# A change to a kernel

A Trainium2 kernel in Tile. Each change is traced through the code before it is run; then its result is given, and at the end why.

## The inputs

From the reference program:

~~~python
D_MODEL = 2048
BATCH = 1
SEQ = 256
DEPTH = 1
N_DIFF_HEADS = 8
DIFF_QK_DIM = 64
DIFF_V_DIM = 2 * DIFF_QK_DIM
N_DSA_HEADS = 8
DSA_HEAD_DIM = 128
N_IDX_HEADS = 16
IDX_DIM = 64
INDEX_TOPK = 256
D_FF = ((8 * D_MODEL // 3 + 255) // 256) * 256
ROPE_THETA = 500000.0
ROPE_FRACTION = 4
Q_BLOCK = 128
ADA_CHUNKS = 6
RMS_EPS = 1e-6
DIFF_Q = N_DIFF_HEADS * 2 * DIFF_QK_DIM
DIFF_K = N_DIFF_HEADS * 2 * DIFF_QK_DIM
DIFF_V = N_DIFF_HEADS * DIFF_V_DIM
DSA_Q = N_DSA_HEADS * DSA_HEAD_DIM
DSA_K = DSA_HEAD_DIM
DSA_V = DSA_HEAD_DIM
IDX_Q = N_IDX_HEADS * IDX_DIM
IDX_K = IDX_DIM
IDX_W = N_IDX_HEADS
PROJ_SIZES = (DIFF_Q, DIFF_K, DIFF_V, DSA_Q, DSA_K, DSA_V, IDX_Q, IDX_K, IDX_W)
PROJ_TOTAL = sum(PROJ_SIZES)
MIX_WIDTH = DIFF_V + N_DSA_HEADS * DSA_HEAD_DIM
kernel_name = "hybrid_diffattn_dsa_swiglu_adaln"
_drawn_inputs = setup_inputs
def setup_inputs(seed: int = 0) -> dict:
    key = jax.random.key(seed)
    ks = jax.random.split(key, 20)
    f32 = jnp.float32
    def nrm(k, shape, scale):
        return jax.random.normal(k, shape, f32) * scale
    def gain(k, shape):
        return 1.0 + 0.05 * jax.random.normal(k, shape, f32)
    x = jax.random.normal(ks[0], (BATCH, SEQ, D_MODEL), f32)
    c = jax.random.normal(ks[1], (BATCH, D_MODEL), f32)
    offset = jax.random.randint(ks[2], (BATCH, 1), 0, 1024, dtype=jnp.int32)
    positions = (jnp.arange(SEQ, dtype=jnp.int32)[None, :] + offset).astype(jnp.int32)
    return {
        "x": x,
        "c": c,
        "positions": positions,
        "w_ada": nrm(ks[3], (DEPTH, D_MODEL, ADA_CHUNKS * D_MODEL), 0.5 * D_MODEL ** -0.5),
        "b_ada": nrm(ks[4], (DEPTH, ADA_CHUNKS * D_MODEL), 0.02),
        "g_attn_pre": gain(ks[5], (DEPTH, D_MODEL)),
        "g_attn_post": gain(ks[6], (DEPTH, D_MODEL)),
        "g_ffn_pre": gain(ks[7], (DEPTH, D_MODEL)),
        "g_ffn_post": gain(ks[8], (DEPTH, D_MODEL)),
        "w_in": nrm(ks[9], (DEPTH, D_MODEL, PROJ_TOTAL), D_MODEL ** -0.5),
        "lambda_q1": nrm(ks[10], (DEPTH, DIFF_QK_DIM), 0.1),
        "lambda_k1": nrm(ks[11], (DEPTH, DIFF_QK_DIM), 0.1),
        "lambda_q2": nrm(ks[12], (DEPTH, DIFF_QK_DIM), 0.1),
        "lambda_k2": nrm(ks[13], (DEPTH, DIFF_QK_DIM), 0.1),
        "g_diff_sub": gain(ks[14], (DEPTH, DIFF_V_DIM)),
        "w_o": nrm(ks[15], (DEPTH, MIX_WIDTH, D_MODEL), MIX_WIDTH ** -0.5),
        "w_gate": nrm(ks[16], (DEPTH, D_MODEL, D_FF), D_MODEL ** -0.5),
        "w_up": nrm(ks[17], (DEPTH, D_MODEL, D_FF), D_MODEL ** -0.5),
        "w_down": nrm(ks[18], (DEPTH, D_FF, D_MODEL), D_FF ** -0.5),
    }
def setup_inputs(seed=0):
    import zlib
    import numpy as np
    out = dict(_drawn_inputs(seed))
    spreads = {}
    factors = {'g_attn_post': 3.584,
     'g_ffn_pre': 2.887,
     'g_ffn_post': 3.92,
     'lambda_q1': 8.0,
     'lambda_q2': 2.864,
     'g_diff_sub': 4.143}
    for name, (base, spread) in spreads.items():
        noise = np.random.default_rng([zlib.crc32(name.encode()), seed]).standard_normal(out[name].shape)
        drawn = base * np.exp(spread * noise) if base else spread * noise
        out[name] = __import__('jax').numpy.asarray(drawn.astype(out[name].dtype))
    for name, factor in factors.items():
        out[name] = (out[name] * factor).astype(out[name].dtype)
    return out
~~~

## The kernel

This version passes the check below.

~~~python
import math
from contextlib import ExitStack
import numpy as np
import concourse.bacc as _bacc
import concourse.bass as bass
import concourse.tile as tile
from concourse import mybir
from concourse.bass_utils import run_bass_kernel_spmd as _run
from concourse.masks import make_identity
from concourse._compat import with_exitstack
F32 = mybir.dt.float32
F32R = mybir.dt.float32r
I32 = mybir.dt.int32
BF16 = mybir.dt.bfloat16
AF = mybir.ActivationFunctionType
ALU = mybir.AluOpType
AX = mybir.AxisListType
PSUM = bass.MemoryType.PSUM
P = 128
S = 256
T = 2
D = 2048
KT = D // P
NPROJ = 5456
DFF = 5632
EPS = 1e-6
NEG = -(2.0 ** 100)
TOPK = min(256, S // 4)
C_DQ, C_DK, C_DV, C_SQ, C_SK, C_SV, C_IQ, C_IK, C_IW = (
    0, 1024, 2048, 3072, 4096, 4224, 4352, 5376, 5440)
LAM_INIT = 0.8 - 0.6 * math.exp(-0.3 * 0)
IDX_SCALE = (16 ** -0.5) * (64 ** -0.5)
INV_FREQ = [float(np.float32(500000.0 ** (-(2 * i) / 32.0))) for i in range(16)]
TWO_PI = 2.0 * math.pi
GROUPS = (1, 1, 2, 4, 8)
GA_DVE = (2, 3)
F_DVE = (2,)
A_DVE = ()
RATE = (1, 1, 1, 2)
ATT = 1
FRATE = 2
RAW = 5
WB = 3
AHEAD = 2
GF_EVERY = 2
NSPLIT = 2
NCOLS = 113
CW1 = 6.28125
CW2 = 0.0019350051879882812
CW3 = TWO_PI - CW1 - CW2
class Packed:
    def __init__(self, flat):
        self.flat, self.at, self.loads = flat, 0, []
    def take(self, k0, nk, c0, n):
        a, self.at = self.at, self.at + P * nk * n
        self.loads.append((a, k0, nk, c0, n))
        return self.flat[a:self.at].rearrange("(p k n) -> p k n", k=nk, n=n)
    def lay_out(self, w):
        o = np.empty(w.size, w.dtype)
        assert self.at == w.size
        for a, k0, nk, c0, n in self.loads:
            v = w[k0 * P:(k0 + nk) * P, c0:c0 + n].reshape(nk, P, n)
            o[a:a + P * nk * n] = v.transpose(1, 0, 2).reshape(-1)
        return o
@with_exitstack
def layer(ctx, tc, x, vecs, positions, w_ada, b_ada, g_attn_post, g_ffn_post, w_in, lambda_q1,
          lambda_k1, lambda_q2, lambda_k2, w_o, w_gate, w_up, w_down, out):
    nc = tc.nc
    PE, DVE, ACT, POOL, SP = nc.tensor, nc.vector, nc.scalar, nc.gpsimd, nc.sync
    uid = [0]
    def nm(s):
        uid[0] += 1
        return f"{s}{uid[0]}"
    const = ctx.enter_context(tc.tile_pool(name="const", bufs=1))
    wp = ctx.enter_context(tc.tile_pool(name="wp", bufs=1))
    big = ctx.enter_context(tc.tile_pool(name="big", bufs=1))
    mmp = ctx.enter_context(tc.tile_pool(name="mmp", bufs=4, space=PSUM))
    trp = ctx.enter_context(tc.tile_pool(name="trp", bufs=3, space=PSUM))
    adp = ctx.enter_context(tc.tile_pool(name="adp", bufs=1, space=PSUM))
    def mm_bank():
        return mmp.tile([P, 512], F32, tag="mm", name=nm("mm"))
    def tr_bank():
        return trp.tile([P, 512], F32, tag="tr", name=nm("tr"))
    def ct(shape, name, dt=F32):
        return const.tile(shape, dt, tag=name, name=name)
    ident = ct([P, P], "ident")
    make_identity(nc, ident)
    ones = ct([P, P], "ones")
    POOL.memset(ones, 1.0)
    nhalf = ct([P, 8], "nhalf")
    POOL.memset(nhalf, -0.5)
    M = ct([P, 384], "mask")
    POOL.memset(M, 0.0)
    for c0 in (0, 256):
        POOL.affine_select(out=M[:, c0:c0 + P], in_=M[:, c0:c0 + P], pattern=[[-1, P]],
                           compare_op=ALU.is_ge, fill=NEG, base=0, channel_multiplier=1)
    warm = ct([P, 1], "warm")
    ACT.activation(warm, nhalf[:, 0:1], AF.Silu)
    sel = ct([P, 2], "sel")
    for i in range(2):
        DVE.tensor_reduce(sel[:, i:i + 1], ident[:, i::32], axis=AX.X, op=ALU.add)
    cols = ct([P, NCOLS], "cols")
    SP.dma_start(cols, vecs)
    pos_i = ct([P, T], "pos_i", I32)
    ACT.dma_start(pos_i, positions[0].rearrange("(t p) -> p t", p=P))
    class Halves:
        def __init__(self, name, nk):
            self.parts = [big.tile([P, nk, S], F32R, tag=f"big{i}", name=nm(name)) for i in range(2)]
        def __getitem__(self, at):
            return self.parts[at[1]][(at[0],) + at[2:]]
    xs = big.tile([P, T, D], F32, tag="big0", name="xs")
    xT = big.tile([P, KT, S], F32, tag="big1", name="xT")
    xd = x[0].rearrange("(t p) d -> p t d", p=P)
    for t in range(T):
        SP.dma_start(xs[:, t], xd[:, t])
    gA, bA, gF, bF = cols[:, 16:32], cols[:, 32:64], cols[:, 64:80], cols[:, 80:112]
    csil = ct([P, KT], "csil")
    ACT.activation(csil, cols[:, 0:16], AF.Silu)
    c33 = ct([P, KT, 33], "c33")
    POOL.memset(c33, 0.0)
    DVE.tensor_copy(c33[:, :, 1], csil)
    def rstd(o, ss, n, width, eng=DVE):
        t_ = const.tile([P, n], F32, tag=f"rs{n}", name=nm("rs"), bufs=2)
        eng.tensor_scalar(t_, ss, 1.0 / width, EPS, op0=ALU.mult, op1=ALU.add)
        POOL.tensor_tensor(o, t_, nhalf[:, :n], op=ALU.pow)
    def wload(rows, k0, nk, c0, n, more=None):
        raw = wp.tile([P, 2048], F32, tag="raw", name=nm("raw"), bufs=RAW)
        rv = raw[:, :nk * n].rearrange("p (k n) -> p k n", n=n)
        SP.dma_start(rv, rows.take(k0, nk, c0, n))
        parts = {}
        for a in range(0, nk, 2):
            m = min(2, nk - a)
            step = min(n, 1024 // m)
            for b in range(0, n, step):
                w = min(step, n - b)
                if more is not None and a + m == nk:
                    hi = more.tile([P, 1024], F32R, tag="xhi", name=nm("xhi"))
                    lo = more.tile([P, 1024], F32R, tag="xlo", name=nm("xlo"))
                else:
                    hi = wp.tile([P, 1024], F32R, tag="whi", name=nm("whi"), bufs=WB)
                    lo = wp.tile([P, 1024], F32R, tag="wlo", name=nm("wlo"), bufs=WB)
                hv = hi[:, :m * w].rearrange("p (k n) -> p k n", n=w)
                lv = lo[:, :m * w].rearrange("p (k n) -> p k n", n=w)
                src = rv[:, a:a + m, b:b + w]
                ACT.activation(hv, src, AF.Copy)
                DVE.tensor_tensor(lv, src, hv.bitcast(F32), op=ALU.subtract)
                for i in range(m):
                    for q in range(0, w, 512):
                        e = min(q + 512, w)
                        parts[k0 + a + i, (b + q) // 512] = (hv[:, i, q:e], lv[:, i, q:e])
        return parts
    def mm3(ps, L, lk, t, whi, wlo, start, stop, pin=False):
        hi, lo = L[:, 0, lk, t * P:(t + 1) * P], L[:, 1, lk, t * P:(t + 1) * P]
        i = PE.matmul(ps, lhsT=hi, rhs=whi, start=start, stop=False)
        if pin:
            tc.keep_in_program_order(i)
        PE.matmul(ps, lhsT=hi, rhs=wlo, start=False, stop=False)
        PE.matmul(ps, lhsT=lo, rhs=whi, start=False, stop=stop)
    modA = ct([P, 2, KT], "modA")
    modF = ct([P, 2, KT], "modF")
    units, loaded, used, after = [], [0], [0], []
    def ada_block(col0s, n, on_pe, finish, brow=None):
        st = {}
        kk = 2048 // n
        nu = KT // kk
        nb = len(col0s)
        def new_acc(b):
            st["acc", b] = wp.tile([P, 512], F32, tag="aacc", name=nm("aacc"), bufs=2)
        def load(b, u):
            if u == 0 and brow is not None and (b == 0 or not on_pe):
                new_acc(b)
                if not on_pe:
                    POOL.memset(st["acc", b], 0.0)
                SP.dma_start(st["acc", b][0:1], brow)
            raw = wp.tile([P, 2048], F32, tag="raw", name=nm("raw"), bufs=RAW)
            st[b, u] = raw.rearrange("p (k n) -> p k n", n=n)
            SP.dma_start(st[b, u], w_ada.take(u * kk, kk, col0s[b], n))
        def use(b, u):
            if u == 0 and b == 0 and on_pe:
                st["ps"] = adp.tile([P, 512], F32, tag="ad", name=nm("ad"))
            if u == 0 and brow is None and not on_pe:
                new_acc(b)
            for i in range(kk):
                k = u * kk + i
                w = st[b, u][:, i, :]
                if on_pe:
                    j = k % 4
                    extra = brow is not None and j == 0
                    PE.matmul(st["ps"][32 * j:32 * j + 32, :n], lhsT=c33[:, k, 1 - b:33 - b], rhs=w,
                              start=(b == 0 and k < 4), stop=(b == nb - 1 and k >= 12 and not extra),
                              tile_position=(0, 32 * j))
                    continue
                acc = st["acc", b][:, :n]
                if k == 0 and brow is None:
                    DVE.tensor_scalar(acc, w, csil[:, 0:1], None, op0=ALU.mult)
                else:
                    DVE.scalar_tensor_tensor(acc, w, csil[:, k:k + 1], acc, op0=ALU.mult, op1=ALU.add)
            if u == nu - 1 and b == nb - 1:
                if on_pe:
                    if brow is None:
                        new_acc(0)
                    acc = st["acc", 0]
                    if brow is not None:
                        PE.matmul(st["ps"][0:32, :n], lhsT=ident[0:1, 0:32], rhs=acc[0:1, :n],
                                  start=False, stop=True, tile_position=(0, 0))
                    ACT.activation(acc[:, :n], st["ps"][:, :n], AF.Copy)
                    after.append(lambda: finish([acc]))
                else:
                    after.append(lambda: finish([st["acc", b] for b in range(nb)]))
        for b in range(nb):
            for u in range(nu):
                units.append((lambda b=b, u=u: load(b, u), lambda b=b, u=u: use(b, u)))
    def ada_loads():
        while loaded[0] < min(len(units), used[0] + AHEAD):
            units[loaded[0]][0]()
            loaded[0] += 1
    def ada_finish():
        while after:
            after.pop(0)()
    def ada_step(n=1):
        for _ in range(n):
            ada_finish()
            ada_loads()
            if used[0] < len(units):
                units[used[0]][1]()
                used[0] += 1
        ada_loads()
    def ada_until(n):
        if used[0] < n:
            ada_step(n - used[0])
        ada_finish()
    def ada_cols(dst, chunk, bcol, g, col, n, on_pe):
        m, k0 = n // P, col // P
        def finish(accs):
            ps = tr_bank()
            for i in range(m):
                if len(accs) == 1:
                    PE.matmul(ps[:, 2 * i:2 * i + 2], lhsT=accs[0][:, i * P:(i + 1) * P], rhs=sel,
                              start=True, stop=True)
                else:
                    for b in range(2):
                        PE.matmul(ps[:, 2 * i + b:2 * i + b + 1], lhsT=accs[b][:, i * P:(i + 1) * P],
                                  rhs=ones[:, 0:1], start=True, stop=True)
            d = dst[:, :, k0:k0 + m]
            DVE.tensor_tensor(d, ps[:, :2 * m].rearrange("p (m b) -> p b m", b=2),
                              bcol.rearrange("p (b k) -> p b k", b=2)[:, :, k0:k0 + m], op=ALU.add)
            DVE.scalar_tensor_tensor(d[:, 1], d[:, 1], 1.0, g[:, k0:k0 + m], op0=ALU.add, op1=ALU.mult)
        ada_block([chunk * D + col, (chunk + 1) * D + col], n, on_pe, finish)
    def ada_gate(G, chunk, col, on_pe):
        c0 = chunk * D + col
        def finish(accs):
            ps = tr_bank()
            PE.matmul(ps, lhsT=ones, rhs=accs[0], start=True, stop=True)
            DVE.tensor_tensor(G[:, col:col + 512], ps, G[:, col:col + 512], op=ALU.mult)
        ada_block([c0], 512, on_pe, finish, b_ada[0:1, c0:c0 + 512])
    ssx = ct([P, T], "ssx")
    rx = ct([P, T], "rx")
    for t in range(T):
        ACT.activation(xT[:, 8 * t:8 * t + 8], xs[:, t].rearrange("p (k q) -> p k q", q=S), AF.Square, accum_out=ssx[:, t:t + 1])
    rstd(rx, ssx, T, D)
    def x_tiles(k0):
        for t in range(T):
            xc = xs[:, t, k0 * P:(k0 + 4) * P]
            DVE.tensor_scalar(xc, xc, rx[:, t:t + 1], None, op0=ALU.mult)
            tr = tr_bank()
            for i in range(4):
                PE.transpose(tr[:, i * P:(i + 1) * P], xs[:, t, (k0 + i) * P:(k0 + i + 1) * P], ident)
            ACT.activation(xT[:, k0:k0 + 4, t * P:(t + 1) * P],
                           tr.rearrange("p (k q) -> p k q", k=4), AF.Copy)
    x_tiles(0)
    def make_h(H, src, mod, k, qs=slice(0, S), lk=None, on_act=True):
        lk = k if lk is None else lk
        n = qs.stop - qs.start
        hf = wp.tile([P, S], F32, tag="hf", name=nm("hf"), bufs=2)
        hi, lo = H[:, 0, lk, qs], H[:, 1, lk, qs]
        if on_act:
            ACT.activation(hf[:, :n], src, AF.Identity, bias=mod[:, 0, k:k + 1], scale=mod[:, 1, k:k + 1])
            ACT.activation(hi, hf[:, :n], AF.Copy)
        else:
            ACT.activation(hi, src, AF.Identity, bias=mod[:, 0, k:k + 1], scale=mod[:, 1, k:k + 1])
            DVE.tensor_scalar(hf[:, :n], src, mod[:, 1, k:k + 1], mod[:, 0, k:k + 1],
                              op0=ALU.mult, op1=ALU.add)
        DVE.tensor_tensor(lo, hf[:, :n], hi.bitcast(F32), op=ALU.subtract)
    ph1 = ExitStack()
    pp = ph1.enter_context(tc.tile_pool(name="pp", bufs=1))
    PR = pp.tile([P, T, NPROJ], F32, tag="PR", name="PR")
    Hs = {}
    def group_h(gi, k0, nk):
        if gi % 2:
            H = big.tile([P, 2, max(GROUPS[1::2]), S], F32R, tag="big0", name=nm("h"))
        else:
            H = pp.tile([P, 2, max(GROUPS[0::2]), S], F32R, tag="h0", name=nm("h"))
        for k in range(nk):
            make_h(H, xT[:, k0 + k, :], modA, k0 + k, lk=k)
        Hs[gi] = H
    lam_t = ct([P, 2], "lam_t")
    nlam = ct([P, 1], "nlam")
    def rope(t, c0, heads, d):
        rot = d // 4
        f = rot // 2
        n = heads * rot
        xv = PR[:, t, c0:c0 + heads * d].rearrange("p (h d) -> p h d", d=d)[:, :, :rot] \
            .rearrange("p h (s f) -> p h s f", s=2)
        cst, snt = (cs8, sn8) if f == 8 else (cs, sn)
        m1 = pp.tile([P, P], F32, tag="rp1", name=nm("rp1"), bufs=1)
        m2 = pp.tile([P, P], F32, tag="rp2", name=nm("rp2"), bufs=1)
        v1 = m1[:, :n].rearrange("p (h s f) -> p h s f", s=2, f=f)
        v2 = m2[:, :n].rearrange("p (h s f) -> p h s f", s=2, f=f)
        DVE.tensor_tensor(v1, xv, cst[:, t, None, None, :].to_broadcast([P, heads, 2, f]), op=ALU.mult)
        for s in range(2):
            DVE.tensor_tensor(v2[:, :, s, :], xv[:, :, 1 - s, :],
                               snt[:, t, s, None, :].to_broadcast([P, heads, f]), op=ALU.mult)
        DVE.tensor_tensor(xv, v1, v2, op=ALU.add)
    score = pp.tile([P, 384], F32, tag="score", name="score")
    nsel = pp.tile([P, 384], F32, tag="nsel", name="nsel")
    iwS = pp.tile([P, T, 16], F32, tag="iwS", name="iwS")
    ikT = pp.tile([P, S], F32, tag="ikT", name="ikT")
    skT = pp.tile([P, S], F32, tag="skT", name="skT")
    SEG = (slice(0, 128), slice(128, 384))
    acc_started = [False]
    def idx_keys():
        ik2 = pp.tile([P, T, 2, 64], F32, tag="on", name="ik2", bufs=2)
        tr = tr_bank()
        for t in range(T):
            src = PR[:, t, C_IK:C_IK + 64]
            DVE.tensor_copy(ik2[:, t], src[:, None, :].to_broadcast([P, 2, 64]))
            DVE.tensor_scalar(iwS[:, t], PR[:, t, C_IW:C_IW + 16], IDX_SCALE, None, op0=ALU.mult)
            PE.transpose(tr[:, t * P:(t + 1) * P], ik2[:, t].rearrange("p a b -> p (a b)"), ident)
        DVE.tensor_copy(ikT, tr[:, :S])
    def to_T(dst_cols):
        tr = tr_bank()
        for i, (t, c0) in enumerate(dst_cols):
            PE.transpose(tr[:, i * P:(i + 1) * P], PR[:, t, c0:c0 + P], ident)
        n = len(dst_cols) * P
        o = pp.tile([P, 512], F32, tag="qT", name=nm("qT"), bufs=2)
        ACT.activation(o[:, :n], tr[:, :n], AF.Copy)
        return o
    def idx_pairs(p0):
        st = {}
        def s0():
            st["q"] = to_T([(0, C_IQ + p0 * P), (1, C_IQ + p0 * P),
                            (0, C_IQ + (p0 + 1) * P), (1, C_IQ + (p0 + 1) * P)])
        def pair(j):
            sc = [tr_bank() for _ in range(2)]
            for t in range(T):
                for i in range(2):
                    r = slice(64 * i, 64 * i + 64)
                    PE.matmul(sc[i][:, SEG[t]], lhsT=st["q"][r, (2 * j + t) * P:(2 * j + t + 1) * P],
                              rhs=ikT[r, :P * (t + 1)], start=True, stop=True)
            for i in range(2):
                rl = pp.tile([P, 384], F32, tag="pT", name=nm("rl"), bufs=2)
                ACT.activation(rl, sc[i][:, :384], AF.Relu)
                h = 2 * (p0 + j) + i
                for t in range(T):
                    w = iwS[:, t, h:h + 1]
                    if not acc_started[0]:
                        DVE.tensor_scalar(score[:, SEG[t]], rl[:, SEG[t]], w, None, op0=ALU.mult)
                    else:
                        DVE.scalar_tensor_tensor(score[:, SEG[t]], rl[:, SEG[t]], w,
                                                 score[:, SEG[t]], op0=ALU.mult, op1=ALU.add)
                acc_started[0] = True
        return [s0, lambda: pair(0), lambda: pair(1)]
    jobs, newjobs, active = [], [], []
    def attn_step(admit=1):
        for _ in range(admit):
            if jobs:
                active.append(jobs.pop(0))
        for j in list(active):
            j.pop(0)()
            if not j:
                active.remove(j)
    def top_k():
        m8 = pp.tile([P, T, 8], F32, tag="m8", name="m8")
        def head():
            tr = tr_bank()
            for t in range(T):
                PE.transpose(tr[:, t * P:(t + 1) * P], PR[:, t, C_SK:C_SK + P], ident)
            DVE.tensor_copy(skT, tr[:, :S])
            DVE.tensor_tensor(score, score, M, op=ALU.add)
        def rounds(r0):
            for r in range(r0, r0 + 2):
                for t in range(T):
                    src = (score if r == 0 else nsel)[:, SEG[t]]
                    DVE.max(m8[:, t], src)
                    DVE.match_replace(nsel[:, SEG[t]], m8[:, t], src, NEG)
        def tail():
            DVE.tensor_tensor(nsel, nsel, score, op=ALU.is_equal)
            DVE.tensor_scalar(nsel, nsel, NEG, None, op0=ALU.mult)
        return [head] + [lambda r=r: rounds(r) for r in range(0, TOPK // 8, 2)] + [tail]
    mixT = [None]
    mixed = set()
    def scores(mms):
        sc = [tr_bank() for _ in range(2)]
        for t in range(T):
            for i in range(2):
                l, r = mms(i, t)
                PE.matmul(sc[i][:, SEG[t]], lhsT=l, rhs=r, start=True, stop=True)
        return sc
    def softmax_parts(sc, mask, scale):
        s = pp.tile([P, 2, 384], F32, tag="sc", name=nm("s"), bufs=2)
        mn = pp.tile([P, 2, T], F32, tag="mx", name=nm("mx"), bufs=2)
        l = pp.tile([P, 2, T], F32, tag="l", name=nm("l"), bufs=2)
        for i in range(2):
            for t in range(T):
                DVE.tensor_tensor_reduce(out=s[:, i, SEG[t]], in0=sc[i][:, SEG[t]], in1=mask[:, SEG[t]],
                                         scale=-scale, scalar=2.0 ** 120, op0=ALU.add, op1=ALU.min,
                                         accum_out=mn[:, i, t:t + 1])
            for t in range(T):
                ACT.activation(s[:, i, SEG[t]], s[:, i, SEG[t]], AF.Exp, scale=-1.0,
                               bias=mn[:, i, t:t + 1], accum_out=l[:, i, t:t + 1])
        return s, l
    def p_T(s2d):
        tr = tr_bank()
        for i in range(3):
            PE.transpose(tr[:, i * P:(i + 1) * P], s2d[:, i * P:(i + 1) * P], ident)
        o = pp.tile([P, 384], F32, tag="pT", name=nm("pT"), bufs=2)
        ACT.activation(o, tr[:, :384], AF.Copy)
        return o
    def dsa_pair(j):
        mt = mixT[0]
        c0 = C_SQ + 2 * j * P
        st = {}
        def s0():
            st["q"] = to_T([(0, c0), (1, c0), (0, c0 + P), (1, c0 + P)])
        def s1():
            qT = st["q"]
            sc = scores(lambda i, t: (qT[:, (2 * i + t) * P:(2 * i + t + 1) * P], skT[:, :P * (t + 1)]))
            st["s"], st["l"] = softmax_parts(sc, nsel, 128 ** -0.5)
        def s2():
            s, l = st["s"], st["l"]
            DVE.reciprocal(l, l)
            for i in range(2):
                for t in range(T):
                    ACT.activation(s[:, i, SEG[t]], s[:, i, SEG[t]], AF.Copy, scale=l[:, i, t:t + 1])
            st["p"] = [p_T(s[:, i]) for i in range(2)]
        def s3():
            o = tr_bank()
            v0, v1 = PR[:, 0, C_SV:C_SV + P], PR[:, 1, C_SV:C_SV + P]
            for i in range(2):
                pT, b = st["p"][i], 256 * i
                PE.matmul(o[:, b:b + P], lhsT=v0, rhs=pT[:, 0:128], start=True, stop=True)
                PE.matmul(o[:, b + P:b + 256], lhsT=v0, rhs=pT[:, 128:256], start=True, stop=False)
                PE.matmul(o[:, b + P:b + 256], lhsT=v1, rhs=pT[:, 256:384], start=False, stop=True)
            k = 8 + 2 * j
            ov = o.rearrange("p (k q) -> p k q", k=2)
            ACT.activation(mt[:, 0, k:k + 2, :], ov, AF.Copy)
            DVE.tensor_tensor(mt[:, 1, k:k + 2, :], ov, mt[:, 0, k:k + 2, :].bitcast(F32),
                              op=ALU.subtract)
            mixed.update((k, k + 1))
        return [s0, s1, s2, s3]
    def diff_head(h):
        mt = mixT[0]
        cq, ck, cv = C_DQ + h * P, C_DK + h * P, C_DV + h * P
        st = {}
        def s0():
            st["qk"] = to_T([(0, cq), (1, cq), (0, ck), (1, ck)])
        def s1():
            qk = st["qk"]
            sc = scores(lambda i, t: (qk[64 * i:64 * i + 64, t * P:(t + 1) * P],
                                      qk[64 * i:64 * i + 64, 256:256 + P * (t + 1)]))
            st["s"], st["l"] = softmax_parts(sc, M, 64 ** -0.5)
        def s2():
            s, l = st["s"], st["l"]
            rl = st["rl"] = pp.tile([P, 2, T], F32, tag="rcp", name=nm("rcp"), bufs=4)
            DVE.reciprocal(rl, l)
            w = pp.tile([P, T], F32, tag="w", name=nm("w"), bufs=2)
            DVE.scalar_tensor_tensor(w, l[:, 0, :], nlam, rl[:, 1, :], op0=ALU.mult, op1=ALU.mult)
            for t in range(T):
                DVE.scalar_tensor_tensor(s[:, 0, SEG[t]], s[:, 1, SEG[t]], w[:, t:t + 1],
                                         s[:, 0, SEG[t]], op0=ALU.mult, op1=ALU.add)
            st["a"] = p_T(s[:, 0])
        def s3():
            aT, rl = st["a"], st["rl"]
            v0, v1 = PR[:, 0, cv:cv + P], PR[:, 1, cv:cv + P]
            o = tr_bank()
            PE.matmul(o[:, 0:P], lhsT=aT[:, 0:128], rhs=v0, start=True, stop=True)
            PE.matmul(o[:, P:256], lhsT=aT[:, 128:256], rhs=v0, start=True, stop=False)
            PE.matmul(o[:, P:256], lhsT=aT[:, 256:384], rhs=v1, start=False, stop=True)
            on = st["on"] = pp.tile([P, T, P], F32, tag="on", name=nm("on"), bufs=2)
            ss = pp.tile([P, T], F32, tag="ss", name=nm("ss"), bufs=2)
            for t in range(T):
                ACT.activation(on[:, t], o[:, t * P:(t + 1) * P], AF.Square, scale=rl[:, 0, t:t + 1],
                               accum_out=ss[:, t:t + 1])
            rs = pp.tile([P, T], F32, tag="rsd", name=nm("rsd"), bufs=2)
            rstd(rs, ss, T, P)
            POOL.tensor_tensor(rs, rs, rl[:, 0, :], op=ALU.mult)
            for t in range(T):
                ACT.activation(on[:, t], o[:, t * P:(t + 1) * P], AF.Copy, scale=rs[:, t:t + 1])
        def s4():
            tr = tr_bank()
            for t in range(T):
                PE.transpose(tr[:, t * P:(t + 1) * P], st["on"][:, t], ident)
            ACT.activation(mt[:, 0, h, :], tr[:, :S], AF.Copy, scale=g08)
            DVE.scalar_tensor_tensor(mt[:, 1, h, :], tr[:, :S], g08, mt[:, 0, h, :].bitcast(F32),
                                     op0=ALU.mult, op1=ALU.subtract)
            mixed.add(h)
        return [s0, s1, s2, s3, s4]
    Ga = big.tile([P, D], F32, tag="Ga", name="Ga")
    def attend(ci):
        c0 = ci * 512
        for t in range(T):
            if ci == 10:
                rope(t, C_IQ + 12 * 64, 5, 64)
            elif ci == 9:
                rope(t, C_IQ + 4 * 64, 8, 64)
            elif ci == 8:
                rope(t, C_IQ, 4, 64)
                rope(t, C_SK, 1, 128)
            elif ci in (6, 7):
                rope(t, c0, 4, 128)
            elif ci < 4:
                rope(t, c0, 8, 64)
        if ci == 10:
            idx_keys()
            newjobs.append(idx_pairs(6))
        elif ci == 9:
            newjobs.extend([idx_pairs(2), idx_pairs(4)])
        elif ci == 8:
            newjobs.extend([idx_pairs(0), top_k()])
        elif ci in (6, 7):
            newjobs.extend([dsa_pair(2 * (ci - 6) + j) for j in range(2)])
        elif ci in (2, 3):
            newjobs.extend([diff_head(4 * (ci - 2) + j) for j in range(4)])
    sizes = GROUPS
    need, k0 = [], 0
    for gi, nk in enumerate(sizes):
        k = k0
        while k < k0 + nk:
            w = next(w for w in (4, 2, 1) if w <= k0 + nk - k)
            ada_cols(modA, 0, bA, gA, k * P, w * P, k not in A_DVE)
            k += w
        need.append(len(units))
        k0 += nk
    order = (0, 2, 4, 10, 9, 8, 1, 3, 5, 6, 7)
    while used[0] < need[0]:
        units[used[0]][0]()
        units[used[0]][1]()
        used[0] += 1
    loaded[0] = used[0]
    ada_finish()
    group_h(0, 0, sizes[0])
    g08 = ct([P, 1], "g08")
    DVE.tensor_scalar(g08, cols[:, 112:113], 1.0 - LAM_INIT, None, op0=ALU.mult)
    invf = ct([P, 16], "invf")
    for i in range(16):
        POOL.memset(invf[:, i:i + 1], INV_FREQ[i])
    posf = ct([P, T], "posf")
    DVE.tensor_copy(posf, pos_i)
    ang = ct([P, T, 16], "ang")
    for t in range(T):
        DVE.tensor_scalar(ang[:, t], invf, posf[:, t:t + 1], None, op0=ALU.mult)
    turn_i = ct([P, T, 16], "turn_i", I32)
    turn = ct([P, T, 16], "turn")
    DVE.tensor_scalar(turn, ang, 1.0 / TWO_PI, None, op0=ALU.mult)
    DVE.tensor_copy(turn_i, turn)
    DVE.tensor_copy(turn, turn_i)
    for cw in (CW1, CW2, CW3):
        DVE.scalar_tensor_tensor(ang, turn, -cw, ang, op0=ALU.mult, op1=ALU.add)
    for sgn in (1.0, -1.0):
        DVE.tensor_scalar(turn, ang, sgn * math.pi, sgn * -TWO_PI,
                          op0=ALU.is_gt if sgn > 0 else ALU.is_lt, op1=ALU.mult)
        DVE.tensor_tensor(ang, ang, turn, op=ALU.add)
    DVE.tensor_scalar(ang, ang, 3.1415925, -3.1415925, op0=ALU.min, op1=ALU.max)
    sn = ct([P, T, 2, 16], "sn")
    cs = ct([P, T, 16], "cs")
    ACT.activation(sn[:, :, 1, :], ang, AF.Sin)
    ACT.activation(cs, ang, AF.Sin, scale=0.5)
    DVE.tensor_scalar(sn[:, :, 0, :], sn[:, :, 1, :], -1.0, None, op0=ALU.mult)
    DVE.tensor_tensor(cs, cs, cs, op=ALU.mult)
    DVE.tensor_scalar(cs, cs, -2.0, 1.0, op0=ALU.mult, op1=ALU.add)
    sn8 = ct([P, T, 2, 8], "sn8")
    cs8 = ct([P, T, 8], "cs8")
    DVE.tensor_copy(sn8.rearrange("p t s f -> p (t s) f"),
                    sn.rearrange("p t s f -> p (t s) f")[:, :, ::2])
    DVE.tensor_copy(cs8, cs[:, :, ::2])
    for b in range(4):
        ada_gate(Ga, 2, b * 512, b not in GA_DVE)
    need_ga = len(units)
    for b in range(4):
        ada_cols(modF, 3, bF, gF, b * 512, 512, b not in F_DVE)
        if b == 1:
            need_f1 = len(units)
    need_f2 = len(units)
    k0 = 0
    for gi, nk in enumerate(sizes):
        first, last = gi == 0, gi == len(sizes) - 1
        if last:
            mixT[0] = Halves("mixT", KT)
            tc.keep_in_program_order(SP.dma_start(Ga, g_attn_post[0].partition_broadcast(P)))
        if gi == 2:
            lamv = wp.tile([P, 4, 64], F32, tag="hf", name="lamv", bufs=2)
            for i, lv in enumerate((lambda_q1, lambda_k1, lambda_q2, lambda_k2)):
                tc.keep_in_program_order(SP.dma_start(lamv[:, i, :], lv[0].partition_broadcast(P)))
        if gi == 3:
            for i in range(2):
                DVE.tensor_tensor(lamv[:, 2 * i], lamv[:, 2 * i], lamv[:, 2 * i + 1], op=ALU.mult)
                DVE.tensor_reduce(lam_t[:, i:i + 1], lamv[:, 2 * i], axis=AX.X, op=ALU.add)
            ACT.activation(lam_t, lam_t, AF.Exp)
            DVE.scalar_tensor_tensor(nlam, lam_t[:, 1:2], -LAM_INIT, lam_t[:, 0:1],
                                     op0=ALU.add, op1=ALU.subtract)
        W = {1: 2048, 2: 1024}.get(nk, 512)
        spans = [(c, min(W, NPROJ - c)) for c in range(0, NPROJ, W)]
        if last:
            spans = [(512 * ci, min(512, NPROJ - 512 * ci)) for ci in order]
        blocks = [(si, a) for si in range(len(spans)) for a in range(k0, k0 + nk, 4)]
        ns = len(blocks)
        banks = {}
        for bi, (si, a) in enumerate(blocks):
            s0, sw = spans[si]
            tl = wload(w_in, a, min(4, k0 + nk - a), s0, sw)
            if first and bi == 0:
                for xk in range(4, KT, 4):
                    x_tiles(xk)
            for b in range(0, sw, 512):
                c0, n = s0 + b, min(512, sw - b)
                if a == k0:
                    banks[c0] = [mm_bank() for _ in range(T)]
                for k in range(a, min(a + 4, k0 + nk)):
                    whi, wlo = tl[k, b // 512]
                    for t in range(T):
                        mm3(banks[c0][t][:, :n], Hs[gi], k - k0, t, whi, wlo, k == k0, k == k0 + nk - 1)
                if a + 4 < k0 + nk:
                    continue
                for t in range(T):
                    dst = PR[:, t, c0:c0 + n]
                    if first:
                        ACT.activation(dst, banks[c0][t][:, :n], AF.Copy)
                    else:
                        DVE.tensor_tensor(dst, banks[c0][t][:, :n], dst, op=ALU.add)
                if last:
                    attend(c0 // 512)
            if last:
                ada_step(RATE[bi % len(RATE)])
                for _ in range(ATT):
                    attn_step()
                jobs.extend(newjobs)
                newjobs.clear()
            else:
                lo_, hi_ = need[gi], need[gi + 1]
                goal = lo_ + -(-(hi_ - lo_) * (bi + 1) // max(1, ns - 2))
                if used[0] < min(goal, hi_):
                    ada_step(min(goal, hi_) - used[0])
                elif bi == ns - 2:
                    ada_until(hi_)
                    group_h(gi + 1, k0 + nk, sizes[gi + 1])
        k0 += nk
    mt = mixT[0]
    ssy = ct([P, T, 4], "ssy")
    ry = ct([P, T], "ry")
    def post(bank, t, ci, G, ss, dst, prev=None):
        cs_ = slice(ci * 512, ci * 512 + 512)
        src = bank
        if prev is not None:
            DVE.tensor_tensor(dst[:, t, cs_], bank, dst[:, t, cs_], op=ALU.add)
            src = dst[:, t, cs_]
        j = tr_bank()
        ACT.activation(j, src, AF.Square, accum_out=ss[:, t, ci:ci + 1])
        DVE.tensor_tensor(dst[:, t, cs_], src, G[:, cs_], op=ALU.mult)
    def tail_pair(rows, L, kbase, nk, cs, banks, side, done):
        blocks = [(a, ci) for a in range(0, nk - 4, 4) for ci in cs]
        for a, ci in blocks:
            for (k, _), (whi, wlo) in wload(rows, kbase + a, 4, ci * 512, 512).items():
                for t in range(T):
                    mm3(banks[ci, t], *L(k - kbase), t, whi, wlo, k == kbase, False)
            side()
        tl = {ci: wload(rows, kbase + nk - 4, 4, ci * 512, 512, ph2 if ci == cs[1] else None)
              for ci in cs}
        for t in range(T):
            for ci in cs:
                for (k, _), (whi, wlo) in tl[ci].items():
                    mm3(banks[ci, t], *L(k - kbase), t, whi, wlo, k == kbase, k == kbase + nk - 1,
                        pin=True)
            done[0](t)
        for t in range(T):
            done[1](t)
    def side():
        ada_step(1)
        for _ in range(ATT):
            attn_step()
    def need_mix(ks):
        while not mixed.issuperset(ks):
            attn_step()
    banks = {(ci, t): mm_bank() for ci in (0, 1) for t in range(T)}
    for a in (0, 4, 8, 12):
        need_mix(range(a, a + 4))
        for ci in (0, 1):
            for (k, _), (whi, wlo) in wload(w_o, a, 4, ci * 512, 512).items():
                for t in range(T):
                    mm3(banks[ci, t], mt, k, t, whi, wlo, k == 0, k == KT - 1)
            side()
    while jobs or active:
        attn_step()
    ph1.close()
    ph2 = ctx.enter_context(tc.tile_pool(name="ph2", bufs=1))
    x1 = ph2.tile([P, T, D], F32, tag="x1", name="x1")
    for t in range(T):
        tc.keep_in_program_order(SP.dma_start(x1[:, t], xd[:, t]))
    y = ph2.tile([P, T, D], F32, tag="y", name="y")
    ada_until(need_ga)
    for ci in (0, 1):
        for t in range(T):
            post(banks[ci, t], t, ci, Ga, ssy, y)
    H2 = ph2.tile([P, 2, KT, S], F32R, tag="h2", name="h2")
    sst = ct([P, T], "sst")
    ss1 = ct([P, T, 2], "ss1")
    sss = ct([P, T], "sss")
    r1 = ct([P, T], "r1")
    dg = [ph2.tile([P, P], F32, tag=f"dg{t}", name=f"dg{t}") for t in range(T)]
    def h2_tiles(t, k0, k1):
        for k in range(k0, k1, 4):
            tr = tr_bank()
            for i in range(4):
                PE.matmul(tr[:, i * P:(i + 1) * P], lhsT=x1[:, t, (k + i) * P:(k + i + 1) * P],
                          rhs=dg[t], start=True, stop=True)
            for i in range(4):
                make_h(H2, tr[:, i * P:(i + 1) * P], modF, k + i, slice(t * P, (t + 1) * P),
                       on_act=i % 2 == 1)
    def residual(t):
        for ci in (2, 3):
            post(banks[ci, t], t, ci, Ga, ssy, y)
        DVE.tensor_reduce(sst[:, t:t + 1], ssy[:, t], axis=AX.X, op=ALU.add)
        rstd(ry[:, t:t + 1], sst[:, t:t + 1], 1, D)
        for h in range(2):
            hs = slice(1024 * h, 1024 * h + 1024)
            DVE.scalar_tensor_tensor(x1[:, t, hs], y[:, t, hs], ry[:, t:t + 1], x1[:, t, hs],
                                     op0=ALU.mult, op1=ALU.add)
            ACT.activation(y[:, t, hs], x1[:, t, hs], AF.Square, accum_out=ss1[:, t, h:h + 1])
        POOL.tensor_tensor(sss[:, t:t + 1], ss1[:, t, 0:1], ss1[:, t, 1:2], op=ALU.add)
        rstd(r1[:, t:t + 1], sss[:, t:t + 1], 1, D, POOL)
        POOL.tensor_scalar(dg[t], ident, r1[:, t:t + 1], None, op0=ALU.mult)
    def first_half(t):
        if t == 0:
            ada_until(need_f1)
        h2_tiles(t, 0, 8)
    banks = {(ci, t): mm_bank() for ci in (2, 3) for t in range(T)}
    tail_pair(w_o, lambda k: (mt, k), 0, KT, (2, 3), banks, side, (residual, first_half))
    Gf = big.tile([P, D], F32, tag="Ga", name="Gf")
    tc.keep_in_program_order(SP.dma_start(Gf, g_ffn_post[0].partition_broadcast(P)))
    ssf = ct([P, T, 4], "ssf")
    NG = (4, 4, 3)
    fc = 0
    for gi, ng in enumerate(NG):
        gT = Halves("gT", 16)
        def gslot(k):
            return gT, k
        parts = {}
        if gi == 0:
            part = [ph2.tile([P, 8, 512], F32, tag="y", name="part"),
                    ph2.tile([P, 8, 512], F32, tag="part", name="part2") if NSPLIT > 2 else None]
            for lc in range(NSPLIT):
                for wi, w in enumerate((w_gate, w_up)):
                    banks = [mm_bank() for _ in range(T)]
                    for a in range(0, 8, 4):
                        tl = wload(w, a, 4, lc * 512, 512)
                        for t in range(T):
                            for (k, _), (whi, wlo) in tl.items():
                                mm3(banks[t], H2, k, t, whi, wlo, k == 0, k == 7)
                        if used[0] < need_f2:
                            ada_step(min(FRATE, need_f2 - used[0]))
                    for t in range(T):
                        pt = parts[lc, wi, t] = part[lc // 2][:, 4 * (lc % 2) + 2 * wi + t, :]
                        ACT.activation(pt, banks[t], AF.Copy)
            ada_until(need_f2)
            for t in range(T):
                h2_tiles(t, 8, 16)
            for b in range(4):
                ada_gate(Gf, 5, b * 512, False)
        for lc in range(ng):
            c0 = fc * 512
            sil = []
            for wi, w in enumerate((w_gate, w_up)):
                banks = [mm_bank() for _ in range(T)]
                first = 8 if (lc, wi, 0) in parts else 0
                for a in range(first, KT, 4):
                    for (k, _), (whi, wlo) in wload(w, a, 4, c0, 512).items():
                        for t in range(T):
                            mm3(banks[t], H2, k, t, whi, wlo, k == first, k == KT - 1)
                    if (lc > 0 or gi) and (a // 4) % GF_EVERY == 0:
                        ada_step()
                for t in range(T):
                    src = banks[t]
                    if first:
                        src = parts[lc, wi, t]
                        DVE.tensor_tensor(src, banks[t], src, op=ALU.add)
                    if wi == 0:
                        s_ = ph2.tile([P, 512], F32, tag="sil", name=nm("sil"), bufs=3)
                        ACT.activation(s_, src, AF.Silu)
                        sil.append(s_)
                    else:
                        DVE.tensor_tensor(sil[t], src, sil[t], op=ALU.mult)
                        tr = tr_bank()
                        for i in range(4):
                            PE.transpose(tr[:, i * P:(i + 1) * P], sil[t][:, i * P:(i + 1) * P], ident)
                        g, k = gslot(4 * lc)
                        qs = slice(t * P, (t + 1) * P)
                        tv = tr.rearrange("p (k q) -> p k q", k=4)
                        ACT.activation(g[:, 0, k:k + 4, qs], tv, AF.Copy)
                        DVE.tensor_tensor(g[:, 1, k:k + 4, qs], tv,
                                          g[:, 0, k:k + 4, qs].bitcast(F32), op=ALU.subtract)
            fc += 1
        if gi == 0:
            ff = ph2.tile([P, T, D], F32, tag="y", name="ff")
        def partial(bank, t, ci):
            dst = ff[:, t, ci * 512:ci * 512 + 512]
            if gi == 0:
                ACT.activation(dst, bank, AF.Copy)
            else:
                DVE.tensor_tensor(dst, bank, dst, op=ALU.add)
        kbase = (fc - ng) * 4
        nk = ng * 4
        last = gi == len(NG) - 1
        for ci in range(2 if last else 4):
            banks = [mm_bank() for _ in range(T)]
            for a in range(0, nk, 4):
                for (k, _), (whi, wlo) in wload(w_down, kbase + a, 4, ci * 512, 512).items():
                    g, gk = gslot(k - kbase)
                    for t in range(T):
                        mm3(banks[t], g, gk, t, whi, wlo, k == kbase, k == kbase + nk - 1)
            for t in range(T):
                if not last:
                    partial(banks[t], t, ci)
                else:
                    post(banks[t], t, ci, Gf, ssf, ff, prev=True)
    od = out[0].rearrange("(t p) d -> p t d", p=P)
    def finish_out(t):
        for ci in (2, 3):
            post(banks[ci, t], t, ci, Gf, ssf, ff, prev=True)
        DVE.tensor_reduce(sst[:, t:t + 1], ssf[:, t], axis=AX.X, op=ALU.add)
        rstd(ry[:, t:t + 1], sst[:, t:t + 1], 1, D)
        for ci in range(4):
            cs_ = slice(ci * 512, ci * 512 + 512)
            DVE.scalar_tensor_tensor(ff[:, t, cs_], ff[:, t, cs_], ry[:, t:t + 1], x1[:, t, cs_],
                                     op0=ALU.mult, op1=ALU.add)
            SP.dma_start(od[:, t, cs_], ff[:, t, cs_])
    banks = {(ci, t): mm_bank() for ci in (2, 3) for t in range(T)}
    tail_pair(w_down, gslot, kbase, nk, (2, 3), banks, lambda: None, (finish_out, lambda t: None))
NAMES = ("x", "vecs", "positions", "w_ada", "b_ada", "g_attn_post", "g_ffn_post", "w_in",
         "lambda_q1", "lambda_k1", "lambda_q2", "lambda_k2", "w_o", "w_gate", "w_up", "w_down")
PACKED = ("w_ada", "w_in", "w_o", "w_gate", "w_up", "w_down")
def kernel(**inputs):
    b = inputs["b_ada"][0]
    rows = [inputs["c"][0], inputs["g_attn_pre"][0], b[:4096], inputs["g_ffn_pre"][0], b[6144:10240],
            inputs["g_diff_sub"][0]]
    inputs["vecs"] = np.concatenate([np.asarray(r) for r in rows]).reshape(NCOLS, P).T
    arrays = {n: np.ascontiguousarray(inputs[n]) for n in NAMES}
    nc = _bacc.Bacc("TRN2", target_bir_lowering=False, num_devices=1)
    args = {}
    for n, a in arrays.items():
        shape = (a.size,) if n in PACKED else a.shape
        ap = nc.dram_tensor(f"in_{n}_dram", shape, mybir.dt.from_np(a.dtype), kind="ExternalInput").ap()
        args[n] = Packed(ap) if n in PACKED else ap
    o = nc.dram_tensor("out_0_dram", (1, S, D), F32, kind="ExternalOutput").ap()
    with tile.TileContext(nc, schedule_with_timeline_sim=True) as tc:
        layer(tc, *args.values(), o)
    for n in PACKED:
        arrays[n] = args[n].lay_out(arrays[n][0])
    r = _run(nc, [{f"in_{n}_dram": a for n, a in arrays.items()}], core_ids=[0])
    return r.results[0]["out_0_dram"]
~~~

## The check

Each version is built for the chip and then run in the instruction-level simulator with its race detector on. The run must end, and the outputs must be finite and agree with the reference within bounds. A version can fail by a data race, a semaphore race, a deadlock, NaN or inf, wrong values, a read of memory that it has not written, or a refusal by the build. The simulator fills memory that was never written with NaN and refuses most reads of bytes that still belong to an earlier tile. Tile gives a tile its slot at its first write; tiles of one tag take their slots in the order in which the code first writes them, while other ready work may be reordered; a deadlock over slots is found when the kernel is built. The race detector takes semaphore waits and drains, with what follows from them, as order. Queue order serves between TensorE's matmuls and transposes, except in the row-tile case below; on another engine it does not order a compute instruction's write after an earlier compute instruction's read, whatever the distance. It also counts as data races, when nothing orders them, two engines on one PSUM bank and 32-partition quadrant, reads included; two matmuls from different row tiles of one tiling mode into one bank and quadrant; and two Pool instructions in which different Q7 cores both read or both write the same 16 partitions, the cores being counted from each operand's start partition. A wait on an engine's compute instruction covers its earlier compute instructions. Most reads of SBUF or PSUM bytes last written under another tensor's name are refused, padding included.

## Change 1, to the kernel above

~~~diff
--- before.py
+++ after.py
@@ -35,7 +35,8 @@
 GROUPS = (1, 1, 2, 4, 8)
 GA_DVE = (2, 3)
 F_DVE = (2,)
-A_DVE = ()
+A_DVE = (12,)
+ZIP = (4,)
 RATE = (1, 1, 1, 2)
 ATT = 1
 FRATE = 2
@@ -529,6 +530,9 @@
             w = next(w for w in (4, 2, 1) if w <= k0 + nk - k)
             ada_cols(modA, 0, bA, gA, k * P, w * P, k not in A_DVE)
             k += w
+        if gi in ZIP:
+            a = need[-1] + (len(units) - need[-1]) // 2
+            units[need[-1]:] = [u for pair in zip(units[need[-1]:a], units[a:]) for u in pair]
         need.append(len(units))
         k0 += nk
     order = (0, 2, 4, 10, 9, 8, 1, 3, 5, 6, 7)
~~~

### Trace

1. The hunks.
- Constants: `A_DVE = (12,)` sends the modA block starting at k=12 to the Vector path. `ZIP = (4,)` is new.
- Unit construction: for gi=4, the units after `need[-1]` are split in half and interleaved. This touches the order of w_ada loads, tag `raw` (5 slots), tag `aacc` (2), tag `ad` (1 bank), tag `tr` (3 banks), and c33/csil operands.

2. Unit counts. gi=0: one 128-wide block, kk=16, nu=1, nb=2, so 2 units. gi=1: 2. gi=2: n=256, kk=8, nu=2, so 4. gi=3: n=512, kk=4, nu=4, so 8. gi=4: w=4 at k=8 and again at k=12, 8 units each. `need` is 2, 4, 8, 16, 32. When the ZIP lines run, need[-1]=16, len(units)=32 and a=24. Block A (k=8, PE) is units[16:24]; block B (k=12, DVE) is units[24:32]. The halves are equal, so zip drops nothing. The new order is A00 B00 A01 B01 ... A13 B13, at indices 16 to 31.

3. Could the load order break the packed weights? `Packed.take` records each load when it is called, and `lay_out` fills by that record. All pieces are still taken once, so the size assert holds. Each closure has its own `st`, so A's and B's raw tiles do not mix. Loads run at most AHEAD=2 units forward, against 5 raw slots, and are used in load order. This closes.

4. Is the DVE path legal and initialised? `if k == 0 and brow is None` writes acc first with tensor_scalar over 512 columns; later k use scalar_tensor_tensor on SBUF. `csil` is written before any block. `finish` with two accs does one-column matmuls against `ones[:, 0:1]`, into columns 2i+b, each start and stop. All 8 columns are written and then read. In A, the four row strips of `ad` are started by k<4 at b=0, and no other block writes that bank in between. Values close.

5. Slots of `aacc`, bufs=2. With brow None, B takes its tiles in use: `if u == 0 and brow is None and not on_pe: new_acc(b)`. B00 (index 17) first writes acc B0; B10 (index 25) first writes acc B1. Both are read by B's finish, which is appended only at B13 (index 31). A takes its tile at its last unit, A13 (index 30): `new_acc(0)`, then `ACT.activation(acc[:, :n], st["ps"][:, :n], AF.Copy)`. In first-write order that is B0, B1, A. The third tile needs B0's slot, released only after all accessors of B0, including B's finish matmuls.

6. Can B's finish run ahead of A's copy? Its DVE inputs can: B13 depends only on raw tiles, csil and B1, so other ready work may be moved up. Its matmuls write `ps = tr_bank()`, though. Emission during gi=3: 11 spans of 512, ns=11, goal = 16 + ceil(16*(bi+1)/9). bi=0 gives 18; bi=4 gives 25; bi=7 gives 31, so A13 is used there. At bi=8 the goal is 32; `ada_step(1)` begins with `ada_finish()`, emitting A's finish, and then uses B13. At bi=9 `ada_until(hi_)` emits B's finish. So A's tr tile precedes B's tr tile in the code.

7. Does having 3 tr banks help? Tiles of one tag are first written in code order. The first write to A's tr tile is `PE.matmul(ps[:, 2 * i:2 * i + 2], lhsT=accs[0]...`, which reads A's aacc. B's tr tile may not be first written before it, whatever banks are free. The cycle is:
- A's ACT copy waits for B0's slot.
- B0's release waits for B's finish matmuls.
- Those wait for the first write of A's tr tile.
- That write waits for A's ACT copy.

Nothing in the cycle depends on timing.

8. Could the earlier blocks' aacc tiles change this? The gi=3 PE block's acc is released once its own finish has run, emitted at bi = ns-2 of gi=2, before any zipped use. That only frees the slot for B0/B1. The third live tile remains. In the version before the change, each PE block held one acc, finished before the next block's acc; sequential DVE blocks hold two and finish before the next `new_acc`. Only the interleave places A's `new_acc` between B's tiles and B's finish.

9. Remaining places. Later `ada_gate` and modF units follow index 32 unzipped, and `used[0]`/`need` indices still agree. group_h(4) reads modA columns 8 to 15 after both finishes in the code, so no value fault arises. SBUF does not grow.

10. Weighing: values, packing and indexing close. The aacc/tr cycle of steps 5 to 7 is certain on every schedule and is met while the kernel is built, before any simulated instruction. The forecast is a deadlock over slots.

Verdict before the run: it deadlocks (chance of passing: 4 in 100).

### Result

The version deadlocked.

~~~text
DeadlockException: Deadlock detected!
Tile aacc249_1383 (needed by I-1384, InstActivation from kernel.py::207) is waiting for a slot of tag 'aacc' of pool 'wp' (bufs=2); all of that tag's slots are held by aacc185_1033, aacc229_1272.
Tile ad294_1599 (needed by I-1600, InstMatmult from kernel.py::190) is waiting for a slot of tag 'ad' of pool 'adp' (bufs=1); all of that tag's slots are held by ad183_1026.
Tile raw306_1660 (needed by I-1661, InstDMACopy from kernel.py::130) is waiting for a slot of tag 'raw' of pool 'wp' (bufs=5); all of that tag's slots are held by raw251_1387, raw260_1438, raw295_1604, raw296_1606, raw305_1658.
Tile whi299_1612 (needed by I-1614, InstActivation from kernel.py::146) is waiting for a slot of tag 'whi' of pool 'wp' (bufs=3); all of that tag's slots are held by whi288_1565, whi290_1569, whi297_1608.
If the tiles on a line above must be live at the same time, raise bufs= for their tag or give some of them another tag.
  line 857, in kernel: with tile.TileContext(nc, schedule_with_timeline_sim=True) as tc:
~~~

## Trying a fix

Step 7 found this cycle. The message's aacc249_1383 is block A's accumulator, wanted by the activation I-1384, and aacc185_1033 and aacc229_1272 are B's two. The waits on ad294_1599, raw306_1660 and whi299_1612 back up behind it. Three accumulators must be live together, so the tag needs a third slot, which keeps the interleave.

~~~diff
--- before.py
+++ after.py
@@ -167,5 +167,5 @@
         nb = len(col0s)
         def new_acc(b):
-            st["acc", b] = wp.tile([P, 512], F32, tag="aacc", name=nm("aacc"), bufs=2)
+            st["acc", b] = wp.tile([P, 512], F32, tag="aacc", name=nm("aacc"), bufs=3)
         def load(b, u):
             if u == 0 and brow is not None and (b == 0 or not on_pe):
~~~

With three slots A's copy goes beside B's two accumulators, so A's finish and then B's can run. The first gate's bias tile, loaded two units ahead, waits only for a finish that does not need it. The slot costs 2 KiB per partition; the pools while pp is open sum to about 198 KiB, against roughly 208 usable. Values and instruction order in the code stay. Left over are the space estimate and an unseen second wait. Chance of passing: 90 in 100.

The patched version passed the check.

The run confirms that a third `aacc` slot removes the deadlock and that the larger pool fits beside the others. The patched version was not run on a chip. It is a cure, with `A_DVE = (12,)` and the interleave both kept and no order added. It gives up 2 KiB of each partition. The space totals in the forecast stay estimates, and no other printed place needs the same mend.

## Why change 1 failed

The check's stated rule decides it: tiles of one tag are first written in code order, so a free `tr` bank cannot let B's finish pass A's. Before the change, `A_DVE = ()` left no block with two accumulators among the modA units, and blocks were not interleaved. The `tr` leg follows from that rule and is not printed in the message.

On a chip. The build stops while the instructions are being ordered, so no program exists and nothing reaches a chip.

The trace in hindsight. The forecast was right, and steps 5 to 7 decided it. The run of the patched version bears them out: one more slot of that tag was enough. B13's raw tile is loaded before A13's use, and every printed raw holder is later, which suggests that B's sums were done and only its finish remained.

Step 8 is false in "each PE block held one acc, finished before the next block's acc". A gate with a bias row takes its accumulator in `load`. Gate 0's load, index 32, is issued once `used[0]` is 31, before index 31's use and finish. "sequential DVE blocks hold two and finish before the next `new_acc`" is also wrong for the `GA_DVE` gates: each holds one, and gate 3's load takes its accumulator before gate 2 has finished. Neither error touches the cycle of steps 5 to 7.

To carry over. When blocks that share a small slot tag are interleaved, list the tag's first writes and the finishes that release them in code order. Check that no release which a full tag waits for depends on the waiting tile, either directly or through another tag's tile whose first write needs it.
